# A change to a kernel

A Trainium2 kernel in Tile. Each change is traced through the code before it is run; then its result is given, and at the end why.

## The inputs

From the reference program:

~~~python
D_MODEL = 1024
BATCH = 1
SEQ = 256
DEPTH = 2
D_MIX = D_MODEL
CONV_CH = D_MIX // 4
CONV_K = 31
CONV_IN = 2 * CONV_CH
MLA_NOPE = 64
MLA_ROPE = 32
MLA_V = 64
MLA_QK = MLA_NOPE + MLA_ROPE
MLA_OUT = D_MIX // 2
MLA_HEADS = MLA_OUT // MLA_V
MLA_Q_LORA = D_MODEL // 4
MLA_KV_LORA = D_MODEL // 8
MLA_IN = MLA_Q_LORA + MLA_KV_LORA + MLA_ROPE
ROPE_THETA = 10000.0
Q_BLOCK = 128
RWKV_HEAD = 64
RWKV_CH = D_MIX - CONV_CH - MLA_OUT
RWKV_HEADS = RWKV_CH // RWKV_HEAD
DECAY_LORA = 64
ICLR_LORA = 64
GATE_LORA = 128
RWKV_IN = 3 * RWKV_CH + DECAY_LORA + ICLR_LORA + GATE_LORA
IN_COLS = CONV_IN + MLA_IN + RWKV_IN
D_FF = ((8 * D_MODEL // 3 + 127) // 128) * 128
N_EXPERTS = 8
TOP_K = 2
MOE_FF = 7 * D_MODEL // 2
MOE_BLOCK = 256
N_DENSE = (DEPTH + 1) // 2
N_MOE = DEPTH // 2
N_MOD = 6
RMS_EPS = 1e-6
LN_EPS = 1e-5
RWKV_GN_EPS = 64e-5
kernel_name = 'hybrid_parallel_group_block'
~~~

The reference program's inputs, by name, type and shape:

~~~text
x: float32 [1, 256, 1024]
c: float32 [1, 1024]
positions: int32 [1, 256]
ada_w: float32 [1024, 6144]
ada_b: float32 [6144]
ada_layer_bias: float32 [2, 6144]
norm1_g: float32 [2, 1024]
norm2_g: float32 [2, 1024]
w_in: float32 [2, 1024, 1952]
w_out: float32 [2, 1024, 1024]
conv_w: float32 [2, 31, 256]
conv_b: float32 [2, 256]
conv_ln_g: float32 [2, 256]
conv_ln_b: float32 [2, 256]
mla_q_norm_g: float32 [2, 256]
mla_w_uq: float32 [2, 256, 768]
mla_kv_norm_g: float32 [2, 128]
mla_w_ukv: float32 [2, 128, 1024]
qk_norm_q: float32 [2, 96]
qk_norm_k: float32 [2, 96]
rwkv_mu: float32 [2, 1024]
rwkv_w0: float32 [2, 256]
rwkv_w_up: float32 [2, 64, 256]
rwkv_a0: float32 [2, 256]
rwkv_a_up: float32 [2, 64, 256]
rwkv_g_up: float32 [2, 128, 256]
rwkv_k_k: float32 [2, 256]
rwkv_k_a: float32 [2, 256]
rwkv_r_k: float32 [2, 4, 64]
rwkv_ln_g: float32 [2, 256]
rwkv_ln_b: float32 [2, 256]
ffn_w_gate: float32 [1, 1024, 2816]
ffn_w_up: float32 [1, 1024, 2816]
ffn_w_down: float32 [1, 2816, 1024]
moe_router: float32 [1, 1024, 8]
moe_w_gate: float32 [1, 8, 1024, 3584]
moe_w_up: float32 [1, 8, 1024, 3584]
moe_w_down: float32 [1, 8, 3584, 1024]
~~~

## The kernel

This version passes the check below. Parts that the changes do not touch are left out, as marked.

~~~python
import math
from contextlib import ExitStack
import concourse.bass as bass
import concourse.tile as tile
from concourse import mybir
from concourse._compat import with_exitstack
F32 = mybir.dt.float32
F32R = mybir.dt.float32r
BF16 = mybir.dt.bfloat16
I32 = mybir.dt.int32
AF = mybir.ActivationFunctionType
OP = mybir.AluOpType
AX = mybir.AxisListType
PSUM = bass.MemoryType.PSUM
P = 128
T = 256
D = 1024
KD = 8
L = 2
NE = 8
FF = 2816
NFF = FF // 256
MFF = 3584
NG = MFF // 512
RMS_EPS = 1e-6
LN_EPS = 1e-5
# ... lines 27 to 39 stand in the diff
        ("lb", 48), ("n1", 8), ("n2", 8), ("qn", 2), ("kvn", 1), ("gq", 1), ("gk", 1), ("gr", 64), ("mu", 8), ("a0", 2), ("kk", 2),
        ("ka", 2), ("rk", 2)]
VO, _o = {}, 0
for _n, _w in _VEC:
    VO[_n] = (_o, _w)
    _o += _w
NV = _o
_CST = [("mA", 256), ("mcum", 129), ("lev", 160), ("id32", 32), ("hones", 2), ("ifr", 16)]
_CSM = [("iota", 128), ("mlo", 64), ("mhi", 64)]
CO, _o = {}, 0
for _n, _w in _CST:
    CO[_n] = (_o, _w)
    _o += _w
NC_ = _o
NCM = 256
RN = ("lo", "kT", "rT", "vT")
@with_exitstack
def trunk(ctx: ExitStack, tc: tile.TileContext, A, out, dbg=None, stop=None, soff=0):
    nc = tc.nc
    V, S, G, PE = nc.vector, nc.scalar, nc.gpsimd, nc.tensor
    cst = ctx.enter_context(tc.tile_pool(name="cst", bufs=1))
    big = ctx.enter_context(tc.tile_pool(name="big", bufs=1))
# ... lines 62 to 66 left out
    PB = {"mm": 2, "at": 2, "r0": 1, "r1": 1, "pt": 1, "cv": 1}
    FREE4 = ("r0", "r1", "pt", "cv")
    rot = [0]
    def bank(tag, shape, name):
        if tag is None:
            tag = FREE4[rot[0] % 4]
            rot[0] += 1
        return ps.tile(shape, F32, tag=tag, name=name, bufs=PB[tag])
# ... lines 75 to 95 left out
    vec = cst.tile([P, L, NV], F32, name="vec")
# ... lines 97 to 101 left out
    nc.scalar.dma_start(idt, A["ident"])
    nc.scalar.dma_start(adab, A["adab"])
    nc.scalar.dma_start(vec, A["vec"].rearrange("l p n -> p l n"))
# ... lines 105 to 116 left out
    def vc(l, n, j=0, w=1):
        return vec[:, l, VO[n][0] + j:VO[n][0] + j + w]
    ident = idt
# ... lines 120 to 126 left out
    V.tensor_copy(identb, ident)
# ... lines 128 to 135 left out
    for l in range(L):
# ... lines 137 to 139 left out
        G.tensor_scalar(nkk[:, l], vc(l, "kk", 0, 2), -1.0, None, OP.mult)
        G.tensor_scalar(nka[:, l], vc(l, "ka", 0, 2), -1.0, None, OP.mult)
        G.tensor_scalar(oka[:, l], vc(l, "ka", 0, 2), -1.0, 1.0, OP.mult, OP.add)
        G.tensor_copy(gq[0:64, l], vec[0:64, l, VO["gq"][0]:VO["gq"][0] + 2])
# ... lines 144 to 155 left out
    S.activation(silu, cB, AF.Tanh, scale=0.5)
# ... lines 157 to 159 left out
    def cond_tile(w, j, every):
        acnt[0] += 1
        if every and acnt[0] % every == 0:
# ... lines 163 to 165 left out
            S.activation(w, w, AF.Copy, accum_out=cond[:, j:j + 1])
# ... lines 167 to 173 left out
    def ada_rest(mx):
        for j in range(16, 48):
# ... lines 176 to 180 left out
            yield
        mods(1, 0, 48)
    def gate_row(l, a, tag):
        t_ = big.tile([P, D], F32, tag=tag, name="g" + tag)
        for hf in range(2):
            pb = bank("cv", [P, 4, P], "pgate")
            for k in range(4):
                j = a + 4 * hf + k
                PE.matmul(pb[:, k], mod[:, l, j:j + 1].to_broadcast([P, P]), ident, start=True, stop=True)
# ... lines 190 to 226 left out
    def splitw(src, n=1024, shape=None, eng=None, pool=None):
# ... lines 228 to 232 left out
        if shape is not None:
# ... lines 234 to 239 left out
        PE.matmul(o, aH, bH, start=start, stop=False)
        PE.matmul(o, aH, bL, start=False, stop=False)
        PE.matmul(o, aL, bH, start=False, stop=stop)
# ... lines 243 to 245 left out
    def norm_front(xn, ss):
# ... lines 247 to 252 left out
        for kp in range(4):
            pt = bank(FREE4[kp], [P, 2, T], "pxT")
            for t in range(2):
                for kk in range(2):
                    k = 2 * kp + kk
                    PE.transpose(pt[:, kk, t * P:(t + 1) * P], xn[:, t, k * P:(k + 1) * P], ident)
            xT.append(pt)
        return xT
    def modulate(out_, in_, l, a, k, act=False):
        g, sh = mod[:, l, a + 8 + k:a + 9 + k], mod[:, l, a + k:a + k + 1]
        if act or k % 2:
            S.activation(out_, in_, AF.Identity, scale=g, bias=sh)
# ... lines 265 to 287 left out
    def rproj(l, xT, hH, hL, mx):
        puR = [bank(tg, [P, 2, T], "puR") for tg in ("mm", "mm", "at", "at")]
        wr = None
        if l == 0:
            w2 = mx.tile([P, 4, D], F32, tag="MT", name="w2")
        def stage(j):
# ... lines 294 to 297 left out
            elif i < 6:
# ... lines 299 to 319 left out
                PE.matmul(o, WH[:, c_], hH[:, k], start=st, stop=False)
                PE.matmul(o, WH[:, c_], hL[:, k], start=False, stop=False)
                PE.matmul(o, WL[:, c_], hH[:, k], start=False, stop=sp)
        return puR
    def mixers(l, hH, hL, puR, mx):
        rr = [0]
        mA = C("mA").rearrange("p (f t) -> p f t", f=2)
        lev = C("lev").rearrange("p (l t) -> p l t", l=5)
        def rbank(shape, name):
            rr[0] += 1
            return bank(("r0", "r1")[rr[0] % 2], shape, name)
        def thread_r():
            smA = big.tile([P, D], F32, tag="smA", name="smA")
            nc.sync.dma_start(smA, A["smA"][l])
            lbB = mx.tile([P, T], F32, tag="lbB", name="lbB")
            nc.sync.dma_start(lbB, A["lnb"][l:l + 1].to_broadcast([P, T]))
            u = {}
            for nm, i, pu in zip(RN, (3, 1, 0, 2), puR):
                ut = mx.tile([P, 2, T], F32, tag=nm, name=nm)
                for h in range(2):
# ... lines 340 to 346 stand in the diff
            dump(f"lo{l}", lo)
            tw = mx.tile([P, T], F32, tag="tw", name="tw")
            G.memset(tw[64:65, :], 1.0)
            S.activation(tw[0:64], lo[0:64, 0], AF.Tanh)
            psW = rbank([P, 2, T], "psW")
            for c in range(2):
                PE.matmul(psW[:, c], tw[0:65, c * P:(c + 1) * P], smA[0:65, 0:256], start=True, stop=True)
# ... lines 354 to 373 stand in the diff
                    PE.matmul(psS[:, o:o + 2], sq[:, j, c * P:(c + 1) * P], C("hones"), start=True, stop=True)
            rs = mx.tile([P, 8], F32, tag="krs", name="krs")
            V.tensor_scalar(rs, psS[:, :8], 1e-24, None, OP.max)
# ... lines 377 to 383 stand in the diff
                    o = (c * 2 + j) * 2
# ... lines 385 to 391 stand in the diff
            for j in range(2):
                pc = rbank([P, 2, 129], "pc")
                for c in range(2):
                    PE.matmul(pc[:, c], th1[:, c, j * P:(j + 1) * P], C("mcum"), start=True, stop=True)
                S.activation(Ep[:, j], pc, AF.Exp)
# ... lines 397 to 403 stand in the diff
            kt = mx.tile([P, 2, T], F32, tag="kt", name="kt")
            kp = mx.tile([P, 2, T], F32, tag="rsx", name="kp")
            for j in range(2):
                V.tensor_tensor(AR[:, j, :, 0], c4(kkn)[:, j], Ep[:, j, :, 0:128], OP.mult)
                G.tensor_tensor(AR[:, j, :, 1], c4(rT)[:, j], Ep[:, j, :, 1:129], OP.mult)
                V.tensor_scalar(kp[:, j], na[:, j], nka[:, l, j:j + 1], oka[:, l, j:j + 1], OP.mult, OP.add)
            V.tensor_tensor(bt, kkn, na, OP.mult)
            V.tensor_tensor(kp, kp, kT, OP.mult)
            for j in range(2):
                V.tensor_tensor(c4(bt)[:, j], c4(bt)[:, j], En[:, j, :, 1:129], OP.mult)
                V.tensor_tensor(c4(kt)[:, j], c4(kp)[:, j], En[:, j, :, 1:129], OP.mult)
# ... lines 415 to 428 stand in the diff
                for j in range(2):
                    PE.transpose(pb[:, i, j * P:(j + 1) * P], src[:, j, 0:P], ident)
            S.copy(bktok, pb)
            MT = mx.tile([P, 8, 4, P], F32, tag="MT", name="MT")
            G.memset(MT[64:128, :, :, 0:64], 0.0)
            Rf = mx.tile([P, 1032], F32, tag="EE", name="Rf")[:, :1024].rearrange("p (h t) -> p h t", h=8)
            G.memset(Rf, 0.0)
            T64 = mx.tile([P, 8, 64], F32, tag="kkn", name="T64")[0:64]
            G.memset(T64, 0.0)
# ... lines 438 to 455 stand in the diff
            psG = rbank([P, 2, T], "psG")
            for c in range(2):
                PE.matmul(psG[:, c], sg[:, c * P:(c + 1) * P], smA[:, 512:768], start=True, stop=True)
            gt = mx.tile([P, 2, T], F32, tag="lo", name="gt")
            S.copy(gt, psG)
            Pm = mx.tile([P, 2, T], F32, tag="na", name="Pm")
            Qm = mx.tile([P, 2, T], F32, tag="rT", name="Qm")
            G.tensor_tensor(Qm.rearrange("p c (h i) -> p (c h) i", i=64), vtok.rearrange("p c (h i) -> p (c h) i", i=64),
                            bsum.unsqueeze(2).to_broadcast([P, 8, 64]), OP.mult)
            for c in range(2):
                G.tensor_tensor(Pm[:, c], gt[:, c], smA[:, 768:1024], OP.mult)
                G.tensor_tensor(Qm[:, c], Qm[:, c], lbB, OP.add)
            G.tensor_tensor(Qm, Qm, gt, OP.mult)
            def h4(t_):
                return t_.rearrange("p (h i) -> p h i", h=4)
            for c in range(2):
                for h in range(4):
                    j, s = divmod(h, 2)
                    hc = c * 4 + h
                    r0 = 64 * s
                    pa = rbank([P, 4, P], "pA")
                    arhs = AR[r0:r0 + 64, j, c].rearrange("p a t -> p (a t)")
                    PE.matmul(pa[:, 0:2].rearrange("p a t -> p (a t)"), bt[r0:r0 + 64, j, c * P:(c + 1) * P], arhs, start=True, stop=True)
                    PE.matmul(pa[:, 2:4].rearrange("p a t -> p (a t)"), kt[r0:r0 + 64, j, c * P:(c + 1) * P], arhs, start=True, stop=True)
                    for a_, b_ in ((0, 0), (64, 64)):
# ... lines 481 to 487 stand in the diff
            rt = ("r0", "r1")
            q32 = [slice(32 * i, 32 * i + 32) for i in range(4)]
            NTl, Rr, Tt, Xx = [], [], [], []
            for c in range(2):
                NT = mx.tile([P, 4, 32], F32, tag=f"NT{c}", name="NT")
                for i in range(4):
                    (S.copy if i % 2 else V.tensor_copy)(NT[q32[i]], MT[q32[i], hss[c], 0, q32[i]])
                nl = mx.tile([P, 5, 4, 32], F32, tag=f"NTl{c}", name="NTl")
                V.tensor_tensor(nl, NT.unsqueeze(1).to_broadcast([P, 5, 4, 32]), lev.unsqueeze(2).to_broadcast([P, 5, 4, 32]), OP.mult)
                R = mx.tile([P, 4, 32], F32, tag=f"R{c}", name="R")
                t_ = mx.tile([P, 4, 32], F32, tag=f"T{c}", name="Tt")
                V.tensor_tensor(R, nl[:, 0], C("id32").unsqueeze(1).to_broadcast([P, 4, 32]), OP.add)
                V.transpose(t_.rearrange(fl), R.rearrange(fl))
                NTl.append(nl)
                Rr.append(R)
                Tt.append(t_)
                Xx.append(mx.tile([P, 4, 64], F32, tag=f"X{c}", name="X")[:, :, 0:32])
            for lv in range(1, 5):
                pxy = []
                for c in range(2):
                    pxy.append(bank(rt[c], [P, 2, 4, 32], "pxy"))
                    for i in range(4):
# ... lines 510 to 523 stand in the diff
            for c in range(2):
                x2 = mx.tile([P, 4, 64], F32, tag=f"X{c}", name="X2")[:, :, 0:32]
                X2.append(x2)
                for b in range(2):
                    for h in range(4):
                        PE.matmul(pz[c][q32[2 * b + 1], 0, h], MT[q32[2 * b], c * 4 + h, 0, q32[2 * b + 1]], Tt[c][q32[2 * b], h],
                                  start=True, stop=True)
                for b in range(2):
                    S.copy(x2[q32[2 * b + 1]], pz[c][q32[2 * b + 1], 0])
                for i in range(4):
                    (S.copy if i % 2 else V.tensor_copy)(Rf[q32[i], hss[c], q32[i]], Rr[c][q32[i]])
                S.copy(T64[0:32, hss[c], 0:32], Tt[c][0:32])
                V.tensor_copy(T64[32:64, hss[c], 32:64], Tt[c][32:64])
            for c in range(2):
                for b in range(2):
                    for h in range(4):
                        PE.matmul(pz[c][q32[2 * b], 1, h], X2[c][q32[2 * b + 1], h], Rr[c][q32[2 * b + 1], h], start=True, stop=True)
                for h in range(4):
                    PE.matmul(pz[c][32:64, 2, h], Rr[c][32:64, h], X2[c][32:64, h], start=True, stop=True)
# ... lines 543 to 549 stand in the diff
                    PE.matmul(pz[c][64:128, 0, h], MT[0:64, c * 4 + h, 0, 64:128], T64[:, c * 4 + h], start=True, stop=True)
                x3 = mx.tile([P, 4, 64], F32, tag=f"X{c}", name="X3")
                X3.append(x3)
                S.copy(x3[64:128], pz[c][64:128, 0])
            for c in range(2):
# ... lines 555 to 561 stand in the diff
                for h in range(4):
                    PE.matmul(pwu[c][:, 0, h], MT[:, c * 4 + h, 2], vtok[:, c, h * 64:(h + 1) * 64],
                              start=(c == 0 or h == 0), stop=(c == 0))
                if c == 0:
                    V.tensor_copy(WU[0][:, 0], pwu[0][:, 0])
# ... lines 567 to 573 stand in the diff
                r = slice(64 * s, 64 * s + 64)
                PE.matmul(pS[r, j], bktok[:, 1, h * 64:(h + 1) * 64], vtok[:, 0, h * 64:(h + 1) * 64], start=True, stop=False)
                PE.matmul(pS[r, j], bktok[:, 0, h * 64:(h + 1) * 64], WU[0][:, 1, h], start=False, stop=True)
            for j in range(2):
                for s in range(2):
                    r = slice(64 * s, 64 * s + 64)
                    V.tensor_scalar(S0[r, j, s], pS[r, j], Dd[r, j:j + 1], None, OP.mult)
# ... lines 581 to 587 stand in the diff
            V.tensor_copy(WU[1][:, 1], pwu[1][:, 1])
            for c in range(2):
                py = bank(rt[c], [P, 4, 64], "py")
                for h in range(4):
                    PE.matmul(py[:, h], MT[:, c * 4 + h, 3], vtok[:, c, h * 64:(h + 1) * 64], start=(h == 0), stop=False)
                if c:
                    for j in range(2):
                        PE.matmul(py[:, 2 * j:2 * j + 2].rearrange("p h i -> p (h i)"), AR[:, j, 1, 1],
                                  S0[:, j].rearrange("p s i -> p (s i)"), start=False, stop=False)
                for h in range(4):
                    PE.matmul(py[:, h], MT[:, c * 4 + h, 1], WU[c][:, 1, h], start=False, stop=(h == 3))
                y4 = h4(yt[:, c])
                st = sm.tile([P, 8], F32, tag="st", name="st")
                V.tensor_reduce(st[:, 0:4], py, AX.X, OP.add)
# ... lines 602 to 608 stand in the diff
                powmh(st[:, 4:8], st[:, 4:8], 4)
# ... lines 610 to 616 stand in the diff
            wq = wtile(A["win"][l, 0], 2048)
            wkv = wtile(A["win2"][l], 1280)
            smB = wtile(A["smB"][l], 1536)
            smC = wtile(A["smC"][l], 1024)
            cq = mx.tile([P, 3, T], F32, tag="cq", name="cq")
            csq = mx.tile([P, 2, 8, 96], F32, tag="q", name="csq").rearrange("p t h d -> p (t h d)")[:, :768].rearrange("p (a t) -> p a t", a=3)
            pu = proj256(wq, hH, hL, "pucq")
            for h in range(2):
                S.activation(csq[:, h], pu[:, h], AF.Square)
                V.tensor_scalar(cq[:, h], pu[:, h], vc(l, "qn", h), None, OP.mult)
            rst = mx.tile([P, 4], F32, tag="rst", name="rst")
            pst = bank("pt", [P, 512], "pst")
            for t in range(2):
                for h in range(2):
# ... lines 631 to 637 stand in the diff
            for k in range(KD):
                mm3(pu[:, 0], WH[:, k], WL[:, k], hH[:, k], hL[:, k], k == 0, k == KD - 1)
            WH, WL = splitw(w2[:, :, P:P + 32], 256, (KD, 32))
            for k in range(KD):
                mm3(pu[0:32, 1], WH[:, k], WL[:, k], hH[:, k], hL[:, k], k == 0, k == KD - 1)
            S.activation(csq[:, 2], pu[:, 0], AF.Square)
            V.tensor_scalar(cq[:, 2], pu[:, 0], vc(l, "kvn"), None, OP.mult)
            krT = sm.tile([P, T], F32, tag="F", name="krT")
            S.copy(krT[0:32], pu[0:32, 1])
            kr0 = mx.tile([P, 2, 32], F32, tag="kr0", name="kr0")
            pst = bank("pt", [P, 512], "pst")
            for t in range(2):
                PE.transpose(pst[:, 32 + 32 * t:64 + 32 * t], krT[0:32, t * P:(t + 1) * P], ident[0:32, 0:32])
            S.copy(kr0, pst[:, 32:96].rearrange("p (t d) -> p t d", t=2))
            for t in range(2):
# ... lines 653 to 659 stand in the diff
                g1 = vc(l, "gr", 32 * i, 16).unsqueeze(1).to_broadcast([P, 2, 16])
                g2 = vc(l, "gr", 32 * i + 16, 16).unsqueeze(1).to_broadcast([P, 2, 16])
                G.tensor_tensor(tb[:, i, :, 0], cosT, g1, OP.mult)
                G.tensor_tensor(tb[:, i, :, 1], sinT, g2, OP.mult)
                G.tensor_tensor(tb[:, i, :, 2], sinT, g1, OP.mult)
                G.tensor_tensor(tb[:, i, :, 3], cosT, g2, OP.mult)
            r12 = mx.tile([P, 3, 8, 32], F32, tag="kf", name="r12")
            r1 = r12[:, 0]
            r2 = r12[:, 1]
            def rope(dst, src, tbl, shape, a, b):
                bc = lambda m: tbl[:, m].unsqueeze(1).to_broadcast([P, shape, 16])
                V.tensor_tensor(a[:, :, 0:16], src[:, :, 0:16], bc(0), OP.mult)
                V.tensor_tensor(b[:, :, 0:16], src[:, :, 16:32], bc(1), OP.mult)
                V.tensor_tensor(a[:, :, 16:32], src[:, :, 0:16], bc(2), OP.mult)
                V.tensor_tensor(b[:, :, 16:32], src[:, :, 16:32], bc(3), OP.mult)
                V.tensor_tensor(dst[:, :, 0:16], a[:, :, 0:16], b[:, :, 0:16], OP.subtract)
                V.tensor_tensor(dst[:, :, 16:32], a[:, :, 16:32], b[:, :, 16:32], OP.add)
            rope(krr[:, 0:1], kr0[:, 0:1], tb[:, 1, 0], 1, r1[:, 0:1], r2[:, 0:1])
            rope(krr[:, 1:2], kr0[:, 1:2], tb[:, 1, 1], 1, r1[:, 0:1], r2[:, 0:1])
            yield
            q = mx.tile([P, 2, 8, 96], F32, tag="q", name="q")
            isc = 96.0 ** -0.5
            s8 = mx.tile([P, 2, 2, 8], F32, tag="s8", name="s8")
            kv = big.tile([P, 2, 8, P], F32, tag="xn", name="kv")
            for t in range(2):
                for hf in range(2):
                    pq = bank("at", [P, 512], "pq")
                    for k in range(2):
                        PE.matmul(pq[:, :384], cq[:, k, t * P:(t + 1) * P], smB[:, k * 768 + hf * 384:k * 768 + (hf + 1) * 384],
                                  start=(k == 0), stop=(k == 1))
                    S.activation(q[:, t, hf * 4:(hf + 1) * 4].rearrange("p h d -> p (h d)"), pq[:, :384], AF.Copy, scale=rst[:, t:t + 1])
# ... lines 691 to 697 stand in the diff
                rope(q[:, t, :, 64:96], q[:, t, :, 64:96], tb[:, 0, t], 8, r1, r2)
                j2 = mx.tile([P, 8, 96], F32, tag="ot", name="j2")
                S.activation(j2[:, :, 0:64], kv[:, t, :, 0:64], AF.Square)
                S.activation(j2[:, :, 64:96], kr0[:, t].unsqueeze(1).to_broadcast([P, 8, 32]), AF.Square)
                V.tensor_reduce(s8[:, 1, t], j2, AX.X, OP.add)
# ... lines 703 to 709 stand in the diff
                if h % 4 == 0:
                    kf = mx.tile([P, 2, 4, 96], F32, tag="kf", name="kf")
                    qk["kf"] = kf
                    for t in range(2):
                        r_ = s8[:, 1, t, h:h + 4]
                        V.tensor_tensor(kf[:, t, :, 0:64], kv[:, t, h:h + 4, 0:64], r_.unsqueeze(2).to_broadcast([P, 4, 64]), OP.mult)
                        V.tensor_tensor(kf[:, t, :, 64:96], krr[:, t:t + 1].to_broadcast([P, 4, 32]), r_.unsqueeze(2).to_broadcast([P, 4, 32]), OP.mult)
                qkT = mx.tile([96, 2, T], F32, tag="qkT", name="qkT", bufs=2)
                pt = bank("mm", [P, 2, T], "ptq")
                for i, (src, hh) in enumerate(((q, h), (qk["kf"], h % 4))):
                    for t in range(2):
                        PE.transpose(pt[:96, i, t * P:(t + 1) * P], src[:, t, hh], ident)
                S.activation(qkT[:, 0], pt[:96, 0], AF.Copy, scale=gq[:96, l, 0:1])
                (V.tensor_scalar(qkT[:, 1], pt[:96, 1], gq[:96, l, 1:2], None, OP.mult) if h % 2 else
                 S.activation(qkT[:, 1], pt[:96, 1], AF.Copy, scale=gq[:96, l, 1:2]))
                psc = bank("at", [P, 512], "psc")
                PE.matmul(psc[:, 0:128], qkT[:, 0, 0:P], qkT[:, 1, 0:P], start=True, stop=False)
                PE.matmul(psc[:, 0:128], identb, causb, start=False, stop=True)
                PE.matmul(psc[:, 128:384], qkT[:, 0, P:T], qkT[:, 1], start=True, stop=False)
                PE.matmul(psc[:, 256:384], identb, causb, start=False, stop=True)
                mxx = sm.tile([P, 4], F32, tag="mxx", name="mxx", bufs=4)
                V.tensor_reduce(mxx[:, 0:1], psc[:, 0:128], AX.X, OP.max)
                V.tensor_reduce(mxx[:, 1:2], psc[:, 128:384], AX.X, OP.max)
                V.scalar_tensor_tensor(mxx[:, 0:2], mxx[:, 0:2], -1.0, s8[:, 0, :, h], OP.mult, OP.mult)
                pe = sm.tile([P, 384], F32, tag="pe", name="pe", bufs=3)
                S.activation(pe[:, 0:128], psc[:, 0:128], AF.Exp, scale=s8[:, 0, 0, h:h + 1], bias=mxx[:, 0:1], accum_out=mxx[:, 2:3])
                S.activation(pe[:, 128:384], psc[:, 128:384], AF.Exp, scale=s8[:, 0, 1, h:h + 1], bias=mxx[:, 1:2], accum_out=mxx[:, 3:4])
                V.reciprocal(mxx[:, 2:4], mxx[:, 2:4])
                return psc, pe, mxx
            def head_b(h, psc, pe, mxx):
                ppt = bank("pt", [P, 4, P], "ppt")
                for b in range(3):
                    PE.transpose(ppt[:, b], pe[:, b * P:(b + 1) * P], ident)
                pT = sm.tile([P, 384], F32, tag="pT", name="pT").rearrange("p (b t) -> p b t", b=3)
                (S.copy if h % 2 else V.tensor_copy)(pT, ppt[:, 0:3])
                po = ppt[:, 3].rearrange("p (t d) -> p t d", t=2)
                PE.matmul(po[:, 0], pT[:, 0], kv[:, 0, h, 64:128], start=True, stop=True)
                PE.matmul(po[:, 1], pT[:, 1], kv[:, 0, h, 64:128], start=True, stop=False)
                PE.matmul(po[:, 1], pT[:, 2], kv[:, 1, h, 64:128], start=False, stop=True)
                for t in range(2):
                    S.activation(ot[:, t, h * 64:(h + 1) * 64], po[:, t], AF.Copy, scale=mxx[:, 2 + t:3 + t])
# ... lines 751 to 757 stand in the diff
            for a_ in hq:
                head_b(*a_)
                yield
            dump(f"ot{l}", ot)
            res["ot"] = ot
        def thread_c():
            wa = wtile(A["win"][l, 1], 2048)
            wg = wtile(A["win"][l, 2], 2048)
            ca = mx.tile([P, 2, 2, T], F32, tag="cacc", name="ca")[:, 0]
            yield
            z = mx.tile([P, 2, 30 + T], F32, tag="z", name="z")
            G.memset(z[:, :, 0:30], 0.0)
            pua = proj256(wa, hH, hL, "pua")
            S.copy(ca, pua)
            yield
            pug = proj256(wg, hH, hL, "pug")
            S.activation(z[:, :, 30:], pug, AF.Tanh, scale=0.5)
            V.scalar_tensor_tensor(z[:, :, 30:], z[:, :, 30:], 1.0, ca, OP.add, OP.mult)
            cacc = mx.tile([P, 2, 2, T], F32, tag="cacc", name="cacc")
# ... lines 777 to 789 stand in the diff
                if kk % 2:
                    yield
            for j in range(2):
                V.tensor_tensor(cacc[:, 0, j], cacc[:, 0, j], cacc[:, 1, j], OP.add)
                V.tensor_scalar(cacc[:, 0, j], cacc[:, 0, j], 0.5, vc(l, "cb", j), OP.mult, OP.add)
# ... lines 795 to 815 stand in the diff
                V.tensor_tensor(yc[:, j], yc[:, j], pm2[:, :T], OP.mult)
                S.activation(ysq[:, j], yc[:, j], AF.Tanh, scale=half[:, l, j:j + 1], bias=half[:, l, 2 + j:3 + j])
                S.activation(yc[:, j], yc[:, j], AF.Identity, scale=half[:, l, j:j + 1], bias=half[:, l, 2 + j:3 + j])
                V.scalar_tensor_tensor(yc[:, j], ysq[:, j], 1.0, yc[:, j], OP.add, OP.mult)
            res["yc"] = yc
            yield
        res = {}
# ... lines 823 to 828 stand in the diff
            while live:
                th = min(live, key=lambda t_: t_[1] + t_[3] * t_[2])
# ... lines 831 to 842 stand in the diff
        S.copy(mixH[:, 0:2], yc)
        V.tensor_tensor(mixL[:, 0:2], yc, mixH[:, 0:2].bitcast(F32), OP.subtract)
        dump(f"yc{l}", yc)
        for j2 in range(2):
            pt = bank("pt", [P, 2, T], "ptm")
            for jj in range(2):
                for t in range(2):
                    PE.transpose(pt[:, jj, t * P:(t + 1) * P], ot[:, t, (2 * j2 + jj) * P:(2 * j2 + jj + 1) * P], ident)
            S.copy(mixH[:, 2 + 2 * j2:4 + 2 * j2], pt)
            V.tensor_tensor(mixL[:, 2 + 2 * j2:4 + 2 * j2], pt, mixH[:, 2 + 2 * j2:4 + 2 * j2].bitcast(F32), OP.subtract)
        for c in range(2):
            pt = bank(("r0", "r1")[c], [P, 2, P], "ptr")
            c_ = slice(c * P, (c + 1) * P)
            for j in range(2):
                PE.transpose(pt[:, j], yt[:, c, j * P:(j + 1) * P], ident)
            S.copy(mixH[:, 6:8, c_], pt)
            V.tensor_tensor(mixL[:, 6:8, c_], pt, mixH[:, 6:8, c_].bitcast(F32), OP.subtract)
        return mixH, mixL
    def gated_add(acc, gb, sq, ts=(0, 1)):
        xn, ss = sq
# ... lines 863 to 869 left out
    def accs():
        return [[bank(tg, [P, 512], "acc") for _ in range(2)] for tg in ("mm", "at")]
    def outproj(l, mixH, mixL, gb, sq):
# ... lines 873 to 889 left out
        for t in range(2):
            for i in range(3):
                mm(5 + i, t, *last[i])
            gated_add(acc, gb, sq, (t,))
    def dense_ffn(hH, hL, gb, fp, sq):
        acc = accs()
        pend = None
        def down(p, last, ts=(0, 1), W=None):
            f, H, Lo, wd, kk = p
            WH, WL = W or splitw(wd[:, kk * D:(kk + 1) * D])
# ... lines 900 to 904 left out
        for i in range(NFF):
# ... lines 906 to 908 left out
            for kk in range(2):
                f = 2 * i + kk
                pgu = bank(None, [P, 2, T], "pgu")
                for a, w in ((0, wg), (1, wu)):
                    WH, WL = splitw(w[:, :, kk * P:(kk + 1) * P], 1024, (KD, P))
# ... lines 914 to 918 left out
                H = fp.tile([P, T], F32R, tag="h1H", name="h1H", bufs=2)
# ... lines 920 to 922 left out
                if pend is not None and f < 2 * NFF - 1:
                    down(pend, False)
                    pend = None
                pend = [pend, (f, H, Lo, wd, kk)] if pend else (f, H, Lo, wd, kk)
        W = [splitw(p[3][:, p[4] * D:(p[4] + 1) * D]) for p in pend]
        for t in range(2):
            for i in range(2):
                down(pend[i], i == 1, (t,), W[i])
            gated_add(acc, gb, sq, (t,))
    def moe(hF, xn, gb, mp, pl):
# ... lines 933 to 966 left out
        pp = bank("cv", [P, 512], "pp")
# ... lines 968 to 976 left out
        pn = bank("cv", [P, 512], "pn")
# ... lines 978 to 984 left out
        def overflow(fp):
            for e in range(NE):
# ... lines 987 to 992 left out
                for k in range(KD):
                    pg = bank("cv", [P, 512], "pg2")
# ... lines 995 to 1000 left out
                po = bank("cv", [P, 512], "po2")
                for t in range(2):
                    PE.transpose(po[:, t * P:(t + 1) * P], oh[:, t], ident)
                V.tensor_copy(ohT, po[:, 0:256].rearrange("p (t s) -> p t s", t=2))
                y = [bank(t_, [P, 512], "y2") for t_ in ("r0", "r1")]
                for g in range(NG):
                    pgu = [bank("mm", [P, 512], "pG2"), bank("at", [P, 512], "pU2")]
                    for pp_, nm in zip(pgu, ("mg", "mu")):
                        for hf in range(2):
                            w = fp.tile([P, 2048], F32, tag="fw", name="fw", bufs=3)
                            nc.sync.dma_start(w, A[nm][e, g, hf])
                            for kk in range(4):
                                k = hf * 4 + kk
                                PE.matmul(pp_, xg[:, k], w[:, kk * 512:(kk + 1) * 512], start=(k == 0), stop=(k == KD - 1))
# ... lines 1015 to 1017 left out
                    pt = bank("cv", [P, 4, P], "pth2")
                    for i in range(4):
                        PE.transpose(pt[:, i], h1[:, i * P:(i + 1) * P], ident)
                    hT = fp.tile([P, 4, P], F32, tag="hT2", name="hT2")
                    V.tensor_copy(hT, pt)
# ... lines 1023 to 1045 left out
        def nextw(nm, e, g, hf):
            key, w = pre.pop(0) if pre else (order.pop(0), None)
            assert key == (nm, e, g, hf)
            return w if w is not None else wtile(A[nm][e, g, hf], 2048)
        for _ in range(npre - len(pre)):
# ... lines 1051 to 1057 left out
    def experts(mp, xn, gb, slot, wgt, iota, nextw):
        def gather(e):
# ... lines 1060 to 1068 left out
            for k4 in range(2):
                pg = bank("cv", [P, 4, P], "pgth")
                for kk in range(4):
                    k = 4 * k4 + kk
                    for t in range(2):
                        PE.matmul(pg[:, kk], xn[:, t, k * P:(k + 1) * P], oh[:, t], start=(t == 0), stop=(t == 1))
                k_ = slice(4 * k4, 4 * k4 + 4)
                gF = mp.tile([P, 4, P], F32, tag="gF", name="gF")
                for kk in range(4):
                    modulate(gF[:, kk], pg[:, kk], 1, 24, 4 * k4 + kk)
                S.copy(xH[:, k_], gF)
                V.tensor_tensor(xL[:, k_], gF, xH[:, k_].bitcast(F32), OP.subtract)
            po = bank("cv", [P, 512], "poh")
            for t in range(2):
                PE.transpose(po[:, t * P:(t + 1) * P], oh[:, t], ident)
# ... lines 1084 to 1115 left out
        def gateup(e, g):
            xH, xL, _, _ = gth[e]
            pG = bank("mm", [P, 512], "pG")
            pU = bank("at", [P, 512], "pU")
            for pp_, nm in ((pG, "mg"), (pU, "mu")):
                for hf in range(2):
                    w = nextw(nm, e, g, hf)
                    for q2 in range(2):
                        WH, WL = msplit(w[:, q2 * 1024:(q2 + 1) * 1024])
                        for kk in range(2):
                            k = hf * 4 + q2 * 2 + kk
                            cs_ = slice(kk * 512, (kk + 1) * 512)
# ... lines 1128 to 1132 left out
        def down(e, g, h1):
            wds = [nextw("md", e, g, hf) for hf in range(2)]
            pt = bank("pt", [P, 4, P], "pth")
            for i in range(4):
                PE.transpose(pt[:, i], h1[:, i * P:(i + 1) * P], ident)
            H = mp.tile([P, 4, P], F32R, tag="mH", name="mH", bufs=2)
            Lo = mp.tile([P, 4, P], F32R, tag="mL", name="mL", bufs=2)
            S.copy(H, pt)
            V.tensor_tensor(Lo, pt, H.bitcast(F32), OP.subtract)
# ... lines 1142 to 1162 left out
    sq = new_xn()
    for t in range(2):
        for hf in range(2):
            squares(*sq, t, hf)
    for l in range(L):
        with phase_pool(f"mx{l}") as mx:
            xT = norm_front(*sq)
# ... lines 1170 to 1177 left out
        with phase_pool(f"ph{l}") as ph:
            set_extra(ph, EXTRA if l else 8)
            sq = new_xn()
            outproj(l, mixH, mixL, gb, sq)
# ... lines 1182 to 1184 left out
            xT = norm_front(*sq)
            if l == 0:
# ... lines 1187 to 1189 left out
                sq = new_xn()
                dense_ffn(hH, hL, gb2, ph, sq)
                dump(f"xf{l}", x)
                set_extra(None, 0)
            else:
# ... lines 1195 to 1201 left out
                moe(hF, sq[0], gb2, ph, pl)
# ... lines 1203 to 1232 left out
def _pack(i):
# ... lines 1234 to 1245 left out
    d["ident"] = np.eye(P, dtype=np.float32)
# ... lines 1247 to 1249 left out
    vec = np.zeros((L, P, NV), np.float32)
    win, winR, win2, smA, smB, smC, wout = [], [], [], [], [], [], []
    for l in range(L):
        def put(n, a):
            o, w = VO[n]
            vec[l, :a.shape[0], o:o + w] = a
# ... lines 1256 to 1268 left out
        put("kk", cm(i["rwkv_k_k"][l]))
# ... lines 1270 to 1288 left out
    d["vec"] = vec
# ... lines 1290 to 1311 left out
~~~

## The check

Each version is built for the chip and then run in the instruction-level simulator with its race detector on. The run must end, and the outputs must be finite and agree with the reference within bounds. A version can fail by a data race, a semaphore race, a deadlock, NaN or inf, wrong values, a read of memory that it has not written, or a refusal by the build. The simulator fills memory that was never written with NaN and refuses most reads of bytes that still belong to an earlier tile. Tile gives a tile its slot at its first write; tiles of one tag take their slots in the order in which the code first writes them, while other ready work may be reordered; a deadlock over slots is found when the kernel is built.

## Change 1, to the kernel above

~~~diff
--- before.py
+++ after.py
@@ -27,13 +27,15 @@
 GN_EPS = 64e-5
 CK = 31
 RING = 3
-CONV_V = 13
+CONV_V = (13, 13)
 DEPTH_H = 3
+WARM = 2
+WOFF = 100000
 EXTRA = 5
 ADA_P = 3
 ADA_B = 2
 WSPLIT = 2
-SCHED = ((0, 1.0, 0), (6, 1.6, 0), (6, 2.0, 0), (0, 1.6, 0))
+SCHED = (((0, 1.0, 0), (6, 1.6, 0), (6, 2.0, 0), (0, 1.6, 0)), ((0, 1.0, 0), (6, 1.6, 0), (6, 2.0, 0), (0, 1.6, 0)))
 DEC = math.exp(-0.5)
 MID = 63
 _VEC = [("cw", 62), ("cb", 2), ("clg", 2), ("clb", 2),
@@ -340,7 +342,7 @@
                     S.activation(ut[:, h], pu[:, h], AF.Copy, scale=omu[:, l, 2 * i + h:2 * i + h + 1])
                     V.scalar_tensor_tensor(ut[:, h, 1:], pu[:, h, :T - 1], vc(l, "mu", 2 * i + h), ut[:, h, 1:], OP.mult, OP.add)
                 u[nm] = ut
-                yield
+                yield ut[:, 1]
             names = ("rT", "kT", "vT", "lo")
             rT, kT, vT, lo = (u[n] for n in names)
             dump(f"rT{l}", rT)
@@ -354,20 +356,20 @@
             th1 = mx.tile([P, 2, T], F32, tag="th1", name="th1")
             S.activation(th1, psW, AF.Tanh, scale=0.5)
             V.tensor_scalar(th1, th1, 1.0, None, OP.add)
-            yield
+            yield th1[:, 0]
             psA = rbank([P, 2, T], "psA")
             na = mx.tile([P, 2, T], F32, tag="na", name="na")
             for j in range(2):
                 PE.matmul(psA[:, j], smA[64:128, 256 + j * P:256 + (j + 1) * P], lo[64:128, 0], start=True, stop=True)
                 S.activation(na[:, j], psA[:, j], AF.Tanh, scale=0.5, bias=half[:, l, 4 + j:5 + j])
             V.tensor_scalar(na, na, -0.5, -0.5, OP.mult, OP.add)
-            yield
+            yield na[:, 0]
             kkn = mx.tile([P, 2, T], F32, tag="kkn", name="kkn")
             sq = mx.tile([P, 2, T], F32, tag="sq", name="sq")
             for j in range(2):
                 V.tensor_scalar(kkn[:, j], kT[:, j], nkk[:, l, j:j + 1], None, OP.mult)
             S.activation(sq, kkn, AF.Square)
-            psS = bank("cv", [P, 512], "psS")
+            psS = rbank([P, 512], "psS")
             for c in range(2):
                 for j in range(2):
                     o = (c * 2 + j) * 2
@@ -377,7 +379,7 @@
             powmh(rs, rs, 8)
             rsx = mx.tile([P, 8, 64], F32, tag="rsx", name="rsx")
             S.copy(rsx, rs.unsqueeze(2).to_broadcast([P, 8, 64]))
-            yield
+            yield sq[:, 0]
             rkB = rbank([P, 2, T], "rkB")
             for c in range(2):
                 for j in range(2):
@@ -385,7 +387,7 @@
                     PE.matmul(rkB[:, j, c * P:(c + 1) * P], rsx[:, o:o + 2].rearrange("p a b -> p (a b)"), ident,
                               start=True, stop=True)
             V.tensor_tensor(kkn, kkn, rkB, OP.mult)
-            yield
+            yield kkn[:, 0]
             EE = mx.tile([P, 2, 2, 2, 129], F32, tag="EE", name="EE")
             Ep = EE[:, 0]
             En = EE[:, 1]
@@ -397,7 +399,7 @@
                 S.activation(En[:, j], pc, AF.Exp, scale=-1.0)
             def c4(t_):
                 return t_.rearrange("p j (c t) -> p j c t", c=2)
-            yield
+            yield Ep[:, 1, 0]
             AR = mx.tile([P, 2, 2, 2, P], F32, tag="AR", name="AR")
             yield
             bt = mx.tile([P, 2, T], F32, tag="bt", name="bt")
@@ -415,14 +417,14 @@
             Dd = mx.tile([P, 2], F32, tag="Dd", name="Dd")
             for j in range(2):
                 G.tensor_tensor(Dd[:, j:j + 1], Ep[:, j, 0, 128:129], En[:, j, 1, 0:1], OP.mult)
-            yield
+            yield bt[:, 0]
             vtok = mx.tile([P, 2, T], F32, tag="th1", name="vtok")
             pv = rbank([P, 2, T], "pv")
             for c in range(2):
                 for j in range(2):
                     PE.transpose(pv[:, c, j * P:(j + 1) * P], vT[:, j, c * P:(c + 1) * P], ident)
             S.copy(vtok, pv)
-            yield
+            yield vtok[:, 0]
             bktok = mx.tile([P, 2, T], F32, tag="vT", name="bktok")
             pb = rbank([P, 2, T], "pb")
             for i, src in enumerate((bt, kt)):
@@ -438,18 +440,18 @@
             yt = mx.tile([P, 2, T], F32, tag="kT", name="yt")
             S0 = mx.tile([P, 2, 2, 64], F32, tag="S0", name="S0")
             G.memset(S0, 0.0)
-            yield
+            yield bktok[:, 0]
             bon = mx.tile([P, 2, T], F32, tag="sq", name="bon")
             for j in range(2):
                 V.scalar_tensor_tensor(bon[:, j], rT[:, j], vc(l, "rk", j), kp[:, j], OP.mult, OP.mult)
-            psB = bank("cv", [P, 512], "psB")
+            psB = rbank([P, 512], "psB")
             for c in range(2):
                 for j in range(2):
                     o = (c * 2 + j) * 2
                     PE.matmul(psB[:, o:o + 2], bon[:, j, c * P:(c + 1) * P], C("hones"), start=True, stop=True)
             bsum = mx.tile([P, 8], F32, tag="bsum", name="bsum")
             S.copy(bsum, psB[:, :8])
-            yield
+            yield bon[:, 0]
             sg = mx.tile([P, T], F32, tag="tw", name="sg")
             S.activation(sg, lo[:, 1], AF.Tanh, scale=0.5)
             G.tensor_scalar(sg, sg, 0.5, 0.5, OP.mult, OP.add)
@@ -481,7 +483,7 @@
                         V.tensor_tensor(MT[a_:a_ + 64, hc, :, b_:].rearrange("p (x y) t -> p x y t", x=2),
                                         pa[a_:a_ + 64, :, b_:].rearrange("p (x y) t -> p x y t", x=2),
                                         mA[a_:a_ + 64, :, b_:].unsqueeze(1).to_broadcast([64, 2, 2, P - b_]), OP.mult)
-                    yield
+                    yield MT[:, hc, 1]
             yield
             fl = "p h t -> p (h t)"
             hss = [slice(c * 4, c * 4 + 4) for c in range(2)]
@@ -510,14 +512,14 @@
                         for h in range(4):
                             PE.matmul(pxy[c][q32[i], 0, h], NTl[c][q32[i], lv, h], Tt[c][q32[i], h], start=True, stop=True)
                     S.copy(Xx[c], pxy[c][:, 0])
-                    yield
+                    yield Tt[c].rearrange(fl)
                 for c in range(2):
                     for i in range(4):
                         for h in range(4):
                             PE.matmul(pxy[c][q32[i], 1, h], Rr[c][q32[i], h], Xx[c][q32[i], h], start=True, stop=True)
                     V.tensor_tensor(Tt[c], Tt[c], pxy[c][:, 1], OP.add)
                     V.transpose(Rr[c].rearrange(fl), Tt[c].rearrange(fl))
-                    yield
+                    yield Tt[c].rearrange(fl)
             yield
             pz = [bank(rt[c], [P, 4, 4, 32], "pz") for c in range(2)]
             X2, X3 = [], []
@@ -543,7 +545,7 @@
                 V.tensor_copy(T64[32:64, hss[c], 0:32], pz[c][32:64, 2])
                 for b in range(2):
                     S.copy(Rf[q32[2 * b], hss[c], q32[2 * b + 1]], pz[c][q32[2 * b], 1])
-            yield
+            yield Rf[:, 0]
             pz = [bank(rt[c], [P, 2, 4, 64], "pz2") for c in range(2)]
             for c in range(2):
                 for h in range(4):
@@ -555,7 +557,7 @@
                 for h in range(4):
                     PE.matmul(pz[c][0:64, 1, h], X3[c][64:128, h], Rf[64:128, c * 4 + h, 64:128], start=True, stop=True)
                 V.tensor_copy(Rf[0:64, hss[c], 64:128], pz[c][0:64, 1])
-            yield
+            yield Rf[:, 0]
             WU = [mx.tile([P, 2, 4, 64], F32, tag=("bt", "kt")[c], name="WU") for c in range(2)]
             pwu = [bank(rt[c], [P, 2, 4, 64], "pwu") for c in range(2)]
             for c in range(2):
@@ -567,7 +569,7 @@
                     for h in range(4):
                         PE.matmul(pwu[0][:, 1, h], Rf[:, h], WU[0][:, 0, h], start=True, stop=True)
                     V.tensor_copy(WU[0][:, 1], pwu[0][:, 1])
-            yield
+            yield WU[0][:, 0].rearrange("p h i -> p (h i)")
             pS = bank("r0", [P, 2, 64], "pS")
             for h in range(4):
                 j, s = divmod(h, 2)
@@ -581,7 +583,7 @@
             for j in range(2):
                 PE.matmul(pwu[1][:, 0, 2 * j:2 * j + 2].rearrange("p h i -> p (h i)"), AR[:, j, 1, 0],
                           S0[:, j].rearrange("p s i -> p (s i)"), start=False, stop=(j == 1))
-            yield
+            yield WU[0][:, 1].rearrange("p h i -> p (h i)")
             V.tensor_copy(WU[1][:, 0], pwu[1][:, 0])
             for h in range(4):
                 PE.matmul(pwu[1][:, 1, h], Rf[:, 4 + h], WU[1][:, 0, h], start=True, stop=True)
@@ -602,7 +604,7 @@
                 V.tensor_scalar(st[:, 0:4], st[:, 0:4], -1.0 / 64, None, OP.mult)
                 V.tensor_tensor(y4, py, st[:, 0:4].unsqueeze(2).to_broadcast([P, 4, 64]), OP.add)
                 ysq = mx.tile([P, 2, T], F32, tag="rsx", name="ysq")[:, 0].rearrange("p (h i) -> p h i", h=4)
-                yield
+                yield y4.rearrange("p h i -> p (h i)")
                 S.activation(ysq, y4, AF.Square)
                 V.tensor_reduce(st[:, 4:8], ysq, AX.X, OP.add)
                 V.tensor_scalar(st[:, 4:8], st[:, 4:8], 1.0 / 64, GN_EPS, OP.mult, OP.add)
@@ -610,7 +612,7 @@
                 V.tensor_tensor(y4, y4, st[:, 4:8].unsqueeze(2).to_broadcast([P, 4, 64]), OP.mult)
                 V.tensor_tensor(yt[:, c], yt[:, c], Pm[:, c], OP.mult)
                 V.tensor_tensor(yt[:, c], yt[:, c], Qm[:, c], OP.add)
-                yield
+                yield yt[:, c]
             dump(f"yr{l}", yt)
             res["yt"] = yt
         def thread_m():
@@ -631,7 +633,7 @@
                     PE.matmul(pst[:, t:t + 1], csq[:, h, t * P:(t + 1) * P], o256[:, 0:1], start=(h == 0), stop=(h == 1))
             V.tensor_scalar(rst[:, 0:2], pst[:, 0:2], RMS_EPS, None, OP.add)
             powmh(rst[:, 0:2], rst[:, 0:2], 2)
-            yield
+            yield cq[:, 0]
             w2 = wkv[:, :1280].rearrange("p (k c) -> p k c", k=KD)
             pu = bank("mm", [P, 2, T], "pukv")
             WH, WL = splitw(w2[:, :, 0:P], 1024, (KD, P))
@@ -653,7 +655,7 @@
                 PE.matmul(pst[:, t:t + 1], csq[:, 2, t * P:(t + 1) * P], o256[:, 0:1], start=True, stop=True)
             V.tensor_scalar(rst[:, 2:4], pst[:, 0:2], 2.0, RMS_EPS, OP.mult, OP.add)
             powmh(rst[:, 2:4], rst[:, 2:4], 2)
-            yield
+            yield cq[:, 2]
             krr = mx.tile([P, 2, 32], F32, tag="krr", name="krr")
             tb = mx.tile([P, 2, 2, 4, 16], F32, tag="tb", name="tb")
             for i in range(2):
@@ -691,7 +693,7 @@
                     pk = bank("at", [P, 512], "pk")
                     PE.matmul(pk, cq[:, 2, t * P:(t + 1) * P], smC[:, hf * 512:(hf + 1) * 512], start=True, stop=True)
                     S.activation(kv[:, t, hf * 4:(hf + 1) * 4].rearrange("p h d -> p (h d)"), pk, AF.Copy, scale=rst[:, 2 + t:3 + t])
-                    yield
+                    yield q[:, t, hf * 4:(hf + 1) * 4].rearrange("p h d -> p (h d)")
                 j1 = mx.tile([P, 8, 96], F32, tag="ot", name="j1")
                 S.activation(j1, q[:, t], AF.Square)
                 V.tensor_reduce(s8[:, 0, t], j1, AX.X, OP.add)
@@ -703,7 +705,7 @@
                 V.tensor_scalar(s8[:, :, t], s8[:, :, t], 1.0 / 96, RMS_EPS, OP.mult, OP.add)
                 G.tensor_tensor(s8[:, :, t], s8[:, :, t], mhalf[:, 0:16].rearrange("p (a h) -> p a h", a=2), OP.pow)
                 V.tensor_scalar(s8[:, 0, t], s8[:, 0, t], isc, None, OP.mult)
-                yield
+                yield kv[:, t, 0]
             ot = mx.tile([P, 2, 512], F32, tag="ot", name="ot")
             qk = {}
             def head_a(h):
@@ -751,7 +753,7 @@
             hq = []
             for h in range(8):
                 hq.append((h, *head_a(h)))
-                yield
+                yield hq[-1][2]
                 if len(hq) == DEPTH_H:
                     head_b(*hq.pop(0))
                     yield
@@ -777,13 +779,13 @@
             for j in range(2):
                 w0 = VO["cw"][0] + j * CK
                 V.tensor_scalar(cacc[:, 0, j], z[:, j, 0:T], vec[:, l, w0:w0 + 1], None, OP.mult)
-                S.activation(cacc[:, 1, j], z[:, j, CONV_V:CONV_V + T], AF.Copy, scale=vec[:, l, w0 + CONV_V:w0 + CONV_V + 1])
+                S.activation(cacc[:, 1, j], z[:, j, CONV_V[l]:CONV_V[l] + T], AF.Copy, scale=vec[:, l, w0 + CONV_V[l]:w0 + CONV_V[l] + 1])
             for kk in range(1, CK):
                 for j in range(2):
                     wv = vc(l, "cw", j * CK + kk)
-                    if kk < CONV_V:
+                    if kk < CONV_V[l]:
                         V.scalar_tensor_tensor(cacc[:, 0, j], z[:, j, kk:kk + T], wv, cacc[:, 0, j], OP.mult, OP.add)
-                    elif kk > CONV_V:
+                    elif kk > CONV_V[l]:
                         cp = sm.tile([P, T], F32, tag="F", name="cp")
                         S.activation(cp, z[:, j, kk:kk + T], AF.Copy, scale=wv)
                         G.tensor_tensor(cacc[:, 1, j], cacc[:, 1, j], cp, OP.add)
@@ -795,21 +797,21 @@
             yield
             yc = cacc[:, 0]
             ysq = cacc[:, 1]
-            pm = bank("cv", [P, 512], "pm")
+            pm = bank("pt", [P, 512], "pm")
             for j in range(2):
                 PE.matmul(pm[:, :T], o256, yc[:, j], start=(j == 0), stop=(j == 1))
             for j in range(2):
                 V.tensor_tensor(yc[:, j], yc[:, j], pm[:, :T], OP.subtract)
                 S.activation(ysq[:, j], yc[:, j], AF.Square)
             yield
-            pvv = bank("cv", [P, 512], "pvv")
+            pvv = bank("pt", [P, 512], "pvv")
             for t in range(2):
                 for j in range(2):
                     PE.matmul(pvv[:, t:t + 1], ysq[:, j, t * P:(t + 1) * P], o256[:, 0:1], start=(j == 0), stop=(j == 1))
             crs = mx.tile([P, 2], F32, tag="crs", name="crs")
             V.tensor_scalar(crs, pvv[:, 0:2], LN_EPS, None, OP.add)
             powmh(crs, crs, 2)
-            pm2 = bank("cv", [P, 512], "pm2")
+            pm2 = bank("pt", [P, 512], "pm2")
             for t in range(2):
                 PE.matmul(pm2[:, t * P:(t + 1) * P], crs[:, t:t + 1].to_broadcast([P, P]), ident, start=True, stop=True)
             for j in range(2):
@@ -823,6 +825,7 @@
         def background():
             if l == 0:
                 yield from ada_rest(mx)
+        wb = bank("cv", [P, 512], "wb")
         def drive(threads):
             p0 = tc.cur_priority
             live = [[g, a, float(n), 0, p0 + b] for g, a, n, b in threads]
@@ -831,12 +834,16 @@
                 th[3] += 1
                 tc.cur_priority = th[4]
                 try:
-                    next(th[0])
+                    ap = next(th[0])
                     th[4] = tc.cur_priority
+                    if ap is not None and WARM:
+                        tc.cur_priority += WOFF
+                        for _ in range(WARM):
+                            PE.matmul(wb[:, 0:P], ident, ap[:, 0:P], start=True, stop=True)
                 except StopIteration:
                     live.remove(th)
             tc.cur_priority = p0 + 60000
-        drive([(f(), a, n, b) for f, a, n, b in ((thread_r, *SCHED[0]), (thread_m, *SCHED[1]), (thread_c, *SCHED[2]), (background, *SCHED[3]))])
+        drive([(f(), a, n, b) for f, a, n, b in ((thread_r, *SCHED[l][0]), (thread_m, *SCHED[l][1]), (thread_c, *SCHED[l][2]), (background, *SCHED[l][3]))])
         yt, ot, yc = res["yt"], res["ot"], res["yc"]
         mixH = big.tile([P, KD, T], F32R, tag="hH", name="mixH")
         mixL = big.tile([P, KD, T], F32R, tag="hL", name="mixL")
~~~

### Trace

1. The diff, hunk by hunk.
- Constants: `CONV_V` and `SCHED` become per-layer tuples with the old values; `WARM = 2` and `WOFF = 100000` are new.
- thread_r: bare `yield` becomes `yield <ap>`, for `ut`, `th1`, `na`, `sq`, `kkn`, `Ep`, `bt`, `vtok`, `bktok`, `bon`, `MT`, `Tt`, `Rf`, `WU`, `y4`, `yt`.
- `psS` and `psB` move from tag "cv" to `rbank` ("r0"/"r1"), which shifts the `rr` parity of later tiles.
- thread_m: yields `cq`, `q`, `kv[:, t, 0]`, `hq[-1][2]`.
- thread_c: `CONV_V[l]`; `pm`, `pvv`, `pm2` move from "cv" to "pt".
- New PSUM tile `wb`, tag "cv", `[P, 512]`.
- `drive`: after each yield with an ap, two matmuls `wb[:, 0:P] = ident.T @ ap[:, 0:P]`; `SCHED[l][i]`.

2. Constants. `CONV_V[l]` is 13 for both layers, and `SCHED[l][i]` unpacks to the same three numbers, so taps and interleave order are unchanged. `tc.cur_priority` is saved into `th[4]` before `+= WOFF` and restored at the next trip.

3. Is each warm operand legal? Each is an fp32 SBUF tile on 128 partitions, matching fp32 `ident`. Widths: `Ep[:, 1, 0]` 129, `Tt` rearranged 4×32 = 128, `MT[:, hc, 1]` 128, `Rf[:, 0]` 128, `WU` 4×64 = 256, the `q` slice 4×96 = 384, `kv[:, t, 0]` 128. `hq.append((h, *head_a(h)))` with `return psc, pe, mxx` makes index 2 `pe`, an SBUF tile of 384 columns, not `psc`. The output is 128 columns in one bank. All fit `[:, 0:P]`.

4. Who writes those bytes before each yield?
- `ut[:, 1]`: `S.activation(ut[:, h], ...)` at h = 1. `th1`, `na`, `sq`, `kkn`, `bt`, `vtok`, `bktok`, `bon`: written whole just above.
- `Ep[:, 1, 0]`: `S.activation(Ep[:, j], pc, AF.Exp)` at j = 1.
- `MT[:, hc, 1]`, columns 0:128: pass (0,0) writes partitions 0:64, columns 0:128; pass (64,64) writes partitions 64:128, columns 64:128; `G.memset(MT[64:128, :, :, 0:64], 0.0)` fills the corner. This holds for hc = 0 through 7.
- `Tt[c]`: `V.transpose(t_.rearrange(fl), ...)` writes it whole. `Rf`: `G.memset(Rf, 0.0)`.
- `WU[0][:, 0]` and `WU[0][:, 1]`: both copied at c == 0, before the first of the two yields.
- `y4` is `yt[:, c]`, written by `V.tensor_tensor(y4, py, ...)` directly before.
- `cq[:, 0]` from the h loop, `cq[:, 2]` from the "kvn" line. The `q` slice is written in the same (t, hf) trip; `kv[:, t, 0]` at hf = 0; `pe[:, 0:128]` by the first Exp.
No yield exposes an unwritten byte.

5. Can a low-priority matmul read a tile after its slot has gone on? Tile releases a slot only after all accessors of the tile, and the warm matmuls are traced accessors. So `vtok` (tag "th1") waits for the warm read of `th1`, `bon` for that of `sq`, and so on. A warm matmul needs only `ident`, its ap and `wb`, and its ap's writer comes earlier in code than the tag's next tile. It can therefore always issue, provided `wb` has a slot; the cost is delay.

6. Does `wb` get and return the "cv" slot? `PB["cv"]` is 1. The holder just before `wb` is `pxT` for kp = 3 (`FREE4[3]`). `pxT` is consumed by `modulate` before or within `rproj`, and `puR` sits on "mm"/"at", so that release needs nothing from the mixers. `wb` is first written at thread_r's first yield and released after its last matmul. The printed "cv" users inside `mixers` are all moved away. The body of `ada_rest` (lines 176 to 180), `mods` and the call sites of `gate_row` are left out. A `pgate` written later in code than `wb` waits for the last warm matmul, which does not depend on it.

7. `wb` writes: all are `start=True, stop=True` full-array matmuls into one bank, with no reader. The Trainium skill page "TensorE: Matmul & The Clock Gate" states that matmuls start and complete in program order. The collision case across row tiles needs different row tiles in one bank; every `wb` write uses partitions 0:128 of both operands. `start=True` clears bits only in `wb`'s own bank, so open groups such as `pwu[1]` in "r1" are untouched.

8. `rbank` parity in thread_r, with `rr` starting at 0: `psW` r1, `psA` r0, `psS` r1, `rkB` r0, `pc` r1 then r0, `pv` r1, `pb` r0, `psB` r1, `psG` r0, then eight `pA` from r1 to r0. Two insertions restore the old parity by `psG`. Does any tile need the slot of one whose reader comes later?
- `psS` follows `psW`, already read into `th1`.
- `pc` (j = 0) follows `psS`, read by `V.tensor_scalar(rs, psS[:, :8], ...)`; `pc` (j = 1) follows `rkB`, read into `kkn`.
- `psB` follows `pv`, read by `S.copy(vtok, pv)`; the first `pA` follows `psB`, read by `S.copy(bsum, ...)`.
Each reader precedes the successor's first write in code. `[P, 512]` fp32 is 2 KiB, one bank, so the 8-bank total stands.

9. Tag "pt", one slot, now shared by thread_m and thread_c. A cycle needs a tile held across a yield while the other thread's tile is written.
- First `pst`: written and read by `V.tensor_scalar(rst[:, 0:2], ...)` before `yield cq[:, 0]`. Second `pst`: last read before `yield cq[:, 2]`.
- `ppt`: created, written and read out to `ot` inside `head_b`, which has no yield.
- `pm`: read by both subtractions before the `yield`.
- `pvv`: read by `V.tensor_scalar(crs, pvv[:, 0:2], ...)`; `pm2` is then written from `crs`, whose writer is the read that frees `pvv`. `pm2` is last read before `res["yc"] = yc` and the `yield`.
Every "pt" lifetime lies within one segment between yields, so slot order equals code order and each release depends only on earlier code. `pvv` groups run t = 0 to completion before t = 1 starts, so its clear hits finished columns only, whose data stays.

10. Values. `wb` is never read, so nothing from it reaches an output. The warm matmuls only read their operands, which are finite intermediates already consumed elsewhere; the largest, `Ep`, is an exponential that `AR` also multiplies. The arithmetic of the moved tiles is unchanged.

11. Weighing. No printed line yields a fault that is certain. The possible ones rank as: a slot deadlock on "cv" should an omitted line in `ada_rest` or `mods` take that tag during the mixers; then a slot cycle from delayed warm reads, which step 5 closes. The riskiest new access is `yield MT[:, hc, 1]`, closed by `G.memset(MT[64:128, :, :, 0:64], 0.0)`. The version is expected to pass.

Verdict before the run: it passes the check (chance of passing: 80 in 100).

### Result

The version passed the check.

## Why change 1 passed

A near version read memory that it had not written, or went out of bounds:

~~~text
RuntimeError: Attempt to read data for sbuf tensor ysq_2152 (id: 265) accessed memory that's potentially conflicting with
  - kp_900 (line 407, id: 132)
~~~

From that version to this one:

~~~diff
--- before.py
+++ after.py
@@ -605,5 +605,5 @@
                 V.tensor_tensor(y4, py, st[:, 0:4].unsqueeze(2).to_broadcast([P, 4, 64]), OP.add)
                 ysq = mx.tile([P, 2, T], F32, tag="rsx", name="ysq")[:, 0].rearrange("p (h i) -> p h i", h=4)
-                yield ysq.rearrange("p h i -> p (h i)")
+                yield y4.rearrange("p h i -> p (h i)")
                 S.activation(ysq, y4, AF.Square)
                 V.tensor_reduce(st[:, 4:8], ysq, AX.X, OP.add)
~~~

The change turns each yielded access pattern into an operand: `drive` issues `PE.matmul(wb[:, 0:P], ident, ap[:, 0:P], start=True, stop=True)` directly after `next(th[0])` returns. Two rules decide: Tile gives a tile its slot at its first write, and the simulator refuses most reads of bytes that still belong to an earlier tile; the near version's message shows that refusal. So every yielded tile must be written, under its own name, above its yield.

The tightest place is the group-norm yield in thread_r. `ysq` is declared with tag "rsx" just before it, but its first write, `S.activation(ysq, y4, AF.Square)`, comes after it. The near version yielded `ysq`. Tag "rsx" passes from `rsx` to `kp` to `ysq`, so at the first trip (c = 0) those bytes were still `kp`'s, which matches "ysq_2152" conflicting with "kp_900". The message does not name the reading instruction; it is likely the warm matmul, since the yield is the one line that differs.

This version yields `y4`, a view of `yt[:, c]`, which `V.tensor_tensor(y4, py, ..., OP.add)` writes across all 4×64 columns before the yield. `ysq` stands unchanged in the passing kernel, where its first access is the Square write. No printed line reads `wb`, so the warm results reach no output. Behaviour on the chip: not run.

The trace in hindsight. Step 4 decided it: it named the writer of each yielded tile before its yield, including `y4`, written by `V.tensor_tensor(y4, py, ...)`; the yield of `y4` in place of `ysq` is the one line that separates this version from the failing one. Step 11 ranked `yield MT[:, hc, 1]` as the riskiest access; the near run points to the `y4` yield beside the unwritten `ysq`. Step 6 rested on left-out lines: the bodies of `ada_rest` and `mods`, the `gate_row` call sites and the consumption of `pxT`. Step 4 took `h4(yt[:, c])` and the `Rf` memset from printed code. The pass settles the open doubts: no slot deadlock on "cv" or "pt", and none from delayed warm reads.

To carry over. When a change adds dummy instructions that read whatever tile a generator yields, find for each yield the write to that tile, under that name, above the yield. A tile only declared there, on a one-slot tag that an earlier tile has used, still holds the previous tile's bytes.
